# A change to a kernel

A Trainium2 kernel in Tile. Each change is traced through the code before it is run; then its result is given, and at the end why.

## The inputs

From the reference program:

~~~python
D_MODEL = 1024
BATCH = 1
SEQ = 256
DEPTH = 1
DEC_BATCH = 1
DEC_SEQ = 2048
PAST_LEN = 128
EPS = 1e-6
POOL_WINDOWS = (2, 4, 8, 16)
POOL_GROUPS = len(POOL_WINDOWS)
POOL_WIDTH = D_MODEL
POOL_GDIM = POOL_WIDTH // POOL_GROUPS
FOUR_GROUPS = 4
FOUR_WIDTH = D_MODEL // 2
FOUR_GDIM = FOUR_WIDTH // FOUR_GROUPS
ATTN_HEADS = 4
ATTN_WIDTH = D_MODEL // 2
HEAD_DIM = ATTN_WIDTH // ATTN_HEADS
N_MEM = 256
N_BRANCH = 3
IN_SPLITS = (POOL_WIDTH, POOL_WIDTH, FOUR_WIDTH, FOUR_WIDTH, ATTN_WIDTH, ATTN_WIDTH, N_BRANCH * D_MODEL)
IN_WIDTH = sum(IN_SPLITS)
kernel_name = "gated_pool_fourier_memxattn_encoder"
_drawn_inputs = setup_inputs
def setup_inputs(seed: int = 0) -> dict:
    key = jax.random.key(seed)
    ks = jax.random.split(key, 20)
    f32 = jnp.float32
    nrm = lambda k, shp, s: jax.random.normal(k, shp, f32) * s
    return {
        'x_prompt': nrm(ks[0], (BATCH, SEQ, D_MODEL), 1.0),
        'x_sample': nrm(ks[1], (DEC_BATCH, DEC_SEQ, D_MODEL), 1.0),
        'mem_prompt': nrm(ks[2], (BATCH, N_MEM, D_MODEL), 1.0),
        'mem_sample': nrm(ks[3], (DEC_BATCH, N_MEM, D_MODEL), 1.0),
        'norm_in': 1.0 + nrm(ks[4], (DEPTH, D_MODEL), 0.05),
        'norm_mem': 1.0 + nrm(ks[5], (DEPTH, D_MODEL), 0.05),
        'w_in': nrm(ks[6], (DEPTH, D_MODEL, IN_WIDTH), D_MODEL ** -0.5),
        'w_pool_grp': nrm(ks[7], (DEPTH, POOL_GROUPS, POOL_GDIM, POOL_GDIM), POOL_GDIM ** -0.5),
        'pool_scale': 1.0 + nrm(ks[8], (DEPTH, POOL_WIDTH), 0.05),
        'w_four_grp': nrm(ks[9], (DEPTH, FOUR_GROUPS, FOUR_GDIM, FOUR_GDIM), FOUR_GDIM ** -0.5),
        'w_kv': nrm(ks[10], (DEPTH, D_MODEL, 2 * ATTN_WIDTH), D_MODEL ** -0.5),
        'w_pool_out': nrm(ks[11], (DEPTH, POOL_WIDTH, D_MODEL), POOL_WIDTH ** -0.5),
        'w_four_out': nrm(ks[12], (DEPTH, FOUR_WIDTH, D_MODEL), FOUR_WIDTH ** -0.5),
        'w_attn_out': nrm(ks[13], (DEPTH, ATTN_WIDTH, D_MODEL), ATTN_WIDTH ** -0.5),
        'b_gate': nrm(ks[14], (DEPTH, N_BRANCH * D_MODEL), 0.1),
        'w_o': nrm(ks[15], (DEPTH, D_MODEL, D_MODEL), D_MODEL ** -0.5),
        'norm_f': 1.0 + nrm(ks[16], (D_MODEL,), 0.05),
    }
def setup_inputs(seed=0):
    import zlib
    import numpy as np
    out = dict(_drawn_inputs(seed))
    spreads = {}
    factors = {'norm_mem': 8.0, 'pool_scale': 4.466, 'b_gate': 4.364}
    for name, (base, spread) in spreads.items():
        noise = np.random.default_rng([zlib.crc32(name.encode()), seed]).standard_normal(out[name].shape)
        drawn = base * np.exp(spread * noise) if base else spread * noise
        out[name] = __import__('jax').numpy.asarray(drawn.astype(out[name].dtype))
    for name, factor in factors.items():
        out[name] = (out[name] * factor).astype(out[name].dtype)
    return out
~~~

## The kernel

This version passes the check below. Parts that the changes do not touch are left out, as marked.

~~~python
import math
from contextlib import ExitStack
import numpy as np
import concourse.bass as bass
import concourse.tile as tile
from concourse import mybir
from concourse.masks import make_identity
from concourse._compat import with_exitstack
F32 = mybir.dt.float32
F32R = mybir.dt.float32r
AF = mybir.ActivationFunctionType
ALU = mybir.AluOpType
AX = mybir.AxisListType
P = 128
D = 1024
SP_, SS = 256, 2048
T = SP_ + SS
NB = 3
TB = T // NB
H = TB // 2
# ... lines 21 to 24 left out
PV0, PG0, FV0, FG0, Q0, AG0, MG0 = 0, 1024, 2048, 2560, 3072, 3584, 4096
@with_exitstack
def tile_hybrid_encoder(
    ctx: ExitStack,
    tc: tile.TileContext,
    x_prompt, x_sample, mem_prompt, mem_sample, norm_in, norm_mem, w_in, w_pool, pool_scale,
# ... lines 31 to 33 left out
):
    nc = tc.nc
    left = dict(side="left")
    right = dict(side="right")
    perm = tc.alloc_tile_pool(name="perm", bufs=1, **left)
    psum = tc.alloc_tile_pool(name="psum", bufs=4, space=bass.MemoryType.PSUM)
    dram = tc.alloc_tile_pool(name="dram", bufs=1, space=bass.MemoryType.DRAM)
# ... lines 41 to 46 left out
    def temp(name):
        return perm.tile([P, D], F32, tag="temp", name=name, bufs=7)
    def col(name, k=1):
        return perm.tile([P, 4], F32, tag="col", name=name, bufs=16)[:, :k]
    wp_d = dram.tile([D, D], F32, tag="wp", name="wp_d")
    xr_d = dram.tile([6, P, 2048], F32, tag="xr", name="xr_d")
    xq_d = dram.tile([9, P, 7, D], F32R, tag="xq", name="xq_d")
    q_d = dram.tile([4, P, 2, T], F32R, tag="qd", name="q_d")
    zb_d = dram.tile([4, P, 2, T], F32R, tag="zbd", name="zb_d")
    za_d = dram.tile([8, P, 2, T], F32R, tag="zad", name="za_d")
    ag_d = dram.tile([4, P, T], F32, tag="agd", name="ag_d")
# ... lines 58 to 60 left out
    ms_d = dram.tile([2, D, 512], F32R, tag="ms", name="ms_d")
    kv_d = dram.tile([2, 4, P, D], F32R, tag="kv", name="kv_d")
# ... lines 63 to 78 left out
    def split(hi, lo, src):
        nc.scalar.copy(hi, src)
        nc.vector.tensor_sub(lo, src, hi.bitcast(F32))
    class Stream:
# ... lines 83 to 86 left out
        def add(self, ap, width=D):
            self.src.append((ap, width))
            return len(self.src) - 1
        def load_upto(self, i):
            while self.loaded <= min(i, (self.limit or len(self.src)) - 1):
# ... lines 92 to 95 left out
                if len(ap.shape) == 3:
                    v = v.rearrange("p (a b) -> p a b", a=ap.shape[1])
# ... lines 98 to 100 left out
        def raw(self, i):
            self.load_upto(i)
            self.split_n = max(self.split_n, i + 1)
            return self.raws.pop(i)
        def split_upto(self, i):
            while self.split_n <= min(i, (self.limit or len(self.src)) - 1):
# ... lines 107 to 109 left out
                if k in self.alloc:
                    hl = self.alloc[k](k)
                else:
                    hl = hl_tile(f"hl{k}")
                t = self.raws.pop(k)
                split(hl[:, 0, :width], hl[:, 1, :width], t[:, :width])
                self.hls[k] = hl
                self.split_n += 1
                self.load_upto(k + 4)
        def get(self, i):
            self.split_upto(i + 2)
            return self.hls.pop(i)
    st = Stream()
    ring = {"extra": None, "raw": 0, "hl": 0}
    def raw_tile(name):
        ring["raw"] += 1
        if ring["extra"] and ring["raw"] % 5 == 0:
            return ring["extra"].tile([P, D], F32, tag="raw", name=name)
        return perm.tile([P, D], F32, tag="raw", name=name, bufs=4)
    def hl_tile(name):
        ring["hl"] += 1
        if ring["extra"] and ring["hl"] % 5 in (0, 3):
            return ring["extra"].tile([P, 2, D], F32R, tag="hl", name=name, bufs=2)
        return perm.tile([P, 2, D], F32R, tag="hl", name=name, bufs=3)
# ... lines 134 to 138 left out
    e_pv[0].append(st.add(w_in[0:P, PV0:PV0 + 512], 512))
    e_wp = [st.add(w_pool[0:512, :].rearrange("(a p) f -> p a f", p=P))]
    for d in range(1, 8):
        e_pv[0].append(st.add(w_in[d * P:(d + 1) * P, PV0:PV0 + 512], 512))
        if d >= 6:
            e_fv.append(st.add(ftile(w_in, FV0 + (d - 6) * P)))
    e_fv += [st.add(ftile(w_in, FV0 + g * P)) for g in (2, 3)]
    for ci in range(1, len(chunks)):
        for j in range(2):
            e_tok["x", ci, j] = st.add(x_rows(2 * chunks[ci] + j))
        if ci in MEM_AT:
            e_tok["m", ci, 0] = st.add(m_rows(MEM_AT[ci]))
    e_four = st.add(w_four.rearrange("(g p) f -> p g f", p=P), 512)
    e_wp.append(st.add(w_pool[512:1024, :].rearrange("(a p) f -> p a f", p=P)))
    for d in range(8):
        e_pv[1].append(st.add(w_in[d * P:(d + 1) * P, PV0 + 512:PV0 + D], 512))
    e_v = [st.add(w_kv[256 * i:256 * (i + 1), 512:1024].rearrange("(a p) f -> p a f", p=P)) for i in range(4)]
# ... lines 156 to 163 stand in the diff
                  for c in range(4)]
    e_pair = [[[st.add(ftile(w, c0)) for w, c0, _, _ in pr] for pr in pairs] for _ in range(NB)]
    n_pair = len(st.src)
    eb = []
    for b in range(NB):
        e = {"ya": []}
        e["yb"] = [st.add(ftile(w_four_out, c * P), 512) for c in range(8)]
        e["yc"] = [st.add(ftile(w_attn_out, c * P), 512) for c in range(8)]
        e["ya"] = [st.add(ftile(w_pool_out, c * P)) for c in range(8)]
        e["wo"] = [[st.add(w_o[d * P:(d + 1) * P, :]) for d in range(8)]
                   for _ in range(2)]
        eb.append(e)
    def rms_r(ss, k, nm):
        ms, sd, y, t, r = (col(f"{nm}_{q}", k) for q in ("ms", "sd", "y", "t", "r"))
        nc.vector.tensor_scalar(out=ms, in0=ss, scalar1=1.0 / D, scalar2=EPS, op0=ALU.mult, op1=ALU.add)
# ... lines 179 to 198 left out
    fvw = lf.tile([P, 4, 2, D], F32R, tag="fvw", name="fvw")
    lx = tc.alloc_tile_pool(name="lx", bufs=2, **left)
# ... lines 201 to 204 left out
    def bcast(name, src):
        t = temp(name)
        nc.scalar.dma_start(t, bass.AP(src.tensor, src.offset, [[0, P], [1, D]]))
        return t
    def fold_w(h):
        t = st.raw(e_wp[h])
        split(wpl_t[:, 0], wpl_t[:, 1], t.rearrange("p (a b) -> p a b", a=4))
        st.load_upto(e_wp[h] + 4)
    def fold_tr(h, d):
        i = e_pv[h][d]
        src = st.raw(i)
# ... lines 216 to 218 left out
        hl = hl_tile(f"pvT{h}_{d}")
        split(hl[:, 0, :512], hl[:, 1, :512], ps[:, 0, :])
        st.load_upto(i + 4)
        return hl
    def fold_mm(h, d, hl):
        ps = mm_tile(f"pfold{h}_{d}")
        for g in range(2):
            for k in range(2):
                i = 2 * g + k
                for s, (a, c) in enumerate(SPLITS):
                    nc.tensor.matmul(ps[:, 0, g * 256:(g + 1) * 256], lhsT=hl[:, a, i * P:(i + 1) * P],
                                     rhs=wpl_t[:, c, i, :], start=(k == 0 and s == 0), stop=(k == 1 and s == 2))
        out = temp(f"wfold{h}_{d}")
# ... lines 232 to 234 left out
    def prep(kind, ci, j, t=None):
# ... lines 236 to 239 left out
        nm = f"{kind}{ci}_{j}"
        ss = col(f"ss{nm}")
        xn = temp(f"xn{nm}")
        nc.scalar.activation(xn, t, AF.Square, accum_out=ss)
        r = rms_r(ss, 1, f"r{nm}")
# ... lines 245 to 249 left out
    def prep_all(ci):
        out = [prep("x", ci, 0), prep("x", ci, 1)]
        if ci in MEM_AT:
            out.append(prep("m", ci, 0))
        return out
    def transpose8(xn, nm):
        ps = mm_tile(f"pxt{nm}")
# ... lines 257 to 259 left out
    def spill(dst, a, t, c0, n):
        nc.gpsimd.dma_start(dst[a].rearrange("(d p) t -> p d t", p=P)[:, :, c0:c0 + n], t)
    V, G = nc.vector, nc.gpsimd
    def x_sums(x, ta, tb):
        x11, x21, x12, x22 = x
        V.tensor_sub(ta[:, 0], x12, x11)
        V.tensor_sub(ta[:, 1], x22, ta[:, 0])
        V.tensor_sub(tb[:, 0], x22, x12)
        V.tensor_sub(tb[:, 1], x21, ta[:, 1])
    def quarters(src):
        return [src[j][:, 4 * h:4 * h + 4, :].rearrange("p d t -> p (d t)") for j in range(2) for h in range(2)]
    def trans(ci, xn):
        c = chunks[ci]
        xc = lx.tile([P, 2, 2, 2, 512], F32R, tag="xc", name=f"xc{ci}")
        src = []
        for j in range(2):
            ps = transpose8(xn[j], f"{ci}_{j}")
            r = temp(f"xr{ci}_{j}")
            nc.scalar.copy(r, ps.rearrange("p d t -> p (d t)"))
            src.append(r.rearrange("p (d t) -> p d t", d=8))
            v = ps.rearrange("p (h d) t -> p h (d t)", h=2)
            split(xc[:, j, :, 0, :], xc[:, j, :, 1, :], v)
# ... lines 282 to 295 stand in the diff
        hl = hl_tile(f"mhl{ci}").rearrange("p a (d t) -> p a d t", d=8)
        split(hl[:, 0], hl[:, 1], transpose8(xn, f"m{ci}"))
        for a in range(2):
            spill(ms_d, a, hl[:, a], mt * P, P)
    def fv_mm(hl, ps, groups):
        for g in groups:
            o = flat(ps)[:, g * 256:(g + 1) * 256]
            for d in range(8):
                for s, (a, b) in enumerate(SPLITS):
                    nc.tensor.matmul(o, lhsT=fvw[:, g, a, d * P:(d + 1) * P], rhs=hl[:, :, d // 4, b, (d % 4) * P:(d % 4 + 1) * P],
# ... lines 306 to 324 left out
    hl = fold_tr(0, 0)
    fold_w(0)
    x0 = []
    for j in range(2):
        x0.append(temp(f"x0_{j}"))
# ... lines 330 to 332 left out
    def load_fvw(g):
        t = st.raw(e_fv[g])
        split(fvw[:, g, 0, :], fvw[:, g, 1, :], t)
        st.load_upto(e_fv[g] + 4)
    for d in range(8):
        nxt = fold_tr(0, d + 1) if d < 7 else None
        fold_mm(0, d, hl)
        hl = nxt
        if d in (1, 2):
            xn.append(prep("x", 0, d - 1, x0[d - 1]))
# ... lines 343 to 346 left out
    def make_csw(cs):
        t = st.raw(e_four)
        w4 = hl_tile("w4")
        split(w4[:, 0, :512], w4[:, 1, :512], t[:, :512])
        st.load_upto(e_four + 4)
        ps = mm_tile("pcsw")
        for q in range(2):
            for s, (a, c) in enumerate(SPLITS):
# ... lines 355 to 358 left out
    hl = trans(0, xn)
# ... lines 360 to 363 left out
    for ci in range(nchunk):
        ps = mm_tile(f"pfv{ci}")
        fv_mm(hl, ps, (0, 1))
# ... lines 367 to 375 left out
        fv_mm(hl, ps, (2, 3))
        fv_post(chunks[ci], ps)
        if ci == nchunk - 3:
            cs = perm.tile([P, 2, 2, P], F32R, tag="temp", name="cs", bufs=7)
# ... lines 380 to 383 left out
        if ci >= 1 and tabs:
            t, src = tabs.pop(0)
            nc.gpsimd.dma_start(t, src)
        hl = nhl
# ... lines 388 to 396 left out
    def leaf_odd(g):
        e, o = fe[:, g, :], fo[:, g, :]
        lo = lq.tile([P, D], F32, tag="hodd", name=f"hodd{g}", bufs=2)
# ... lines 400 to 402 left out
        (V if g == 0 else G).tensor_add(v[:, 1, :, ::-1], o[:, 1:513].rearrange("p (m q) -> p m q", q=2),
                                        o[:, 1023:511:-1].rearrange("p (m q) -> p m q", q=2))
        return lo
    def leaf_even(g):
# ... lines 407 to 413 left out
        le = lq.tile([P, D], F32, tag="heven", name=f"heven{g}", bufs=2)
# ... lines 415 to 417 left out
        V.tensor_add(v[:, 0], mq(E[:, 0:256]), mq(E[:, 512:256:-1]))
        V.tensor_sub(v[:, 1], mq(E[:, 0:256]), mq(E[:, 512:256:-1]))
        V.tensor_sub(v[:, 2], mq(E[:, 516:772]), mq(E[:, 1028:772:-1]))
        V.tensor_add(v[:, 3, :, ::-1], mq(E[:, 517:773]), mq(E[:, 1027:771:-1]))
# ... lines 422 to 430 left out
    def u_step(g, lv, sel, nm):
        ps = mm_tile(f"pu_{nm}{g}")
        n = len(sel)
        for i, q in enumerate(sel):
            nc.tensor.matmul(flat(ps)[:, i * P:(i + 1) * P], lhsT=lv[:, i * P:(i + 1) * P],
                             rhs=csw[:, q, g * P:(g + 1) * P], start=True, stop=True)
        src = flat(ps)[:, :n * P]
        if nm == "m":
            u = lq.tile([P, 384], F32, tag="um", name=f"um{g}", bufs=2)
            nc.scalar.copy(u, src)
        elif nm == "e":
            u = lq.tile([P, D], F32, tag="ue", name=f"ue{g}", bufs=2)
            nc.scalar.copy(u, src)
        else:
            u = hl_tile(f"u_{nm}{g}")
            split(u[:, 0, :], u[:, 1, :], src)
        return u
    def dft(o, terms):
        n = len(terms)
        for i, (u, k, t, j) in enumerate(terms):
            for s, (a, c) in enumerate(SPLITS):
                nc.tensor.matmul(o, lhsT=u[:, a, k * P:(k + 1) * P], rhs=t[:, j, c, :],
                                 start=(i == 0 and s == 0), stop=(i == n - 1 and s == 2))
    def dft_odd(g, u):
        ps = mm_tile(f"pdo{g}")
        for h, t in enumerate((podd, qodd)):
# ... lines 457 to 459 left out
    def comb_odd(g, ps):
        pc, f = temp(f"pco{g}"), temp(f"fo{g}")
        x = lq.tile([P, 2, 2, 257], F32, tag="x", name=f"xo{g}", bufs=2)
        pc3 = pc[:, :512].rearrange("p (h j) -> p h j", h=2)
        ps3 = ps[:, 1, :].rearrange("p (h j) -> p h j", h=2)
        nc.scalar.copy(pc[:, :512], ps[:, 0, :])
        V.tensor_add(x[:, 0, :, :256], pc3, ps3)
        V.tensor_sub(x[:, 1, :, :256], pc3, ps3)
        v = f.rearrange("p (s j) -> p s j", s=2)
        V.tensor_sub(v[:, :, 0:256], x[:, :, 0, :256], x[:, :, 1, :256])
        V.tensor_add(v[:, ::-1, 511:255:-1], x[:, :, 0, :256], x[:, :, 1, :256])
        nc.sync.dma_start(fo_d[g * P:(g + 1) * P, :], f)
    def dft_even(g, u, um):
        pe, po, pm = mm_tile(f"pee{g}"), mm_tile(f"peo{g}"), mm_tile(f"pem{g}")
        for q, ps in enumerate((pe, po)):
# ... lines 475 to 485 left out
    def comb_even(g, pe, po, pm):
        pc, f = temp(f"pce{g}"), temp(f"fe{g}")
        x = lq.tile([P, 2, 2, 257], F32, tag="x", name=f"xe{g}", bufs=2)
        pc3 = pc[:, :514].rearrange("p (h j) -> p h j", h=2)
        nc.scalar.copy(pc3, pe[:, :, :257])
        V.tensor_add(x[:, 0], pc3, po[:, :, :257])
        V.tensor_sub(x[:, 1], pc3, po[:, :, :257])
        v = f.rearrange("p (s i t) -> p s i t", s=2, t=2)
        V.tensor_sub(v[:, :, 0:128, 0], x[:, :, 0, 0:128], x[:, :, 1, 0:128])
        V.tensor_add(v[:, ::-1, 255:127:-1, 0], x[:, :, 0, 1:129], x[:, :, 1, 1:129])
        V.tensor_sub(v[:, :, 0:128, 1], x[:, :, 0, 129:257], x[:, :, 1, 129:257])
        V.tensor_add(v[:, ::-1, 255:127:-1, 1], x[:, :, 0, 129:257], x[:, :, 1, 129:257])
        nc.sync.dma_start(fe_d[g * P:(g + 1) * P, :], f)
        pr = temp(f"pcp{g}")
        nc.scalar.copy(pr[:, 0:128], pm[:, 0, :128])
        nc.scalar.copy(pr[:, 256:257], pm[:, 0, 128:129])
        V.tensor_sub(pr[:, 128:256], pr[:, 0:128], pm[:, 1, :128])
        V.tensor_add(pr[:, 383:256:-1], pr[:, 1:128], pm[:, 1, 1:128])
        nc.sync.dma_start(fp_d[g * P:(g + 1) * P, :], pr[:, 128:384])
    hl = fold_tr(1, 0)
    ho = he = hm = uo = None
    for d in range(8):
        nxt = fold_tr(1, d + 1) if d < 7 else None
        fold_mm(1, d, hl)
        hl = nxt
# ... lines 511 to 524 left out
        if g < 3:
            load_mn(mn_t[g], g)
        if g < 2:
            ho = leaf_odd(g + 2)
        pe = dft_even(g, ue, um)
        if g < 3:
            ue, um = u_step(g + 1, he, CSE, "e"), u_step(g + 1, hm, (0, 0, 1), "m")
        comb_even(g, *pe)
        if g < 2:
            he, hm = leaf_even(g + 2)
# ... lines 535 to 541 stand in the diff
        xop[o] = t
        fill_xop(b, o)
# ... lines 544 to 555 stand in the diff
    for i in range(4):
        w = st.get(e_v[i])
        for k in range(2):
            d = 2 * i + k
            for m in range(4):
                for s, (a, c) in enumerate(SPLITS):
# ... lines 562 to 568 stand in the diff
        for a in range(2):
            for m in range(2):
                nc.gpsimd.dma_start(
                    kv_d[r, :, :, 512 + a * 256 + m * P:512 + a * 256 + (m + 1) * P].rearrange("h p c -> p h c"),
                    hl[:, a, m * 512:(m + 1) * 512].rearrange("p (h c) -> p h c", h=4))
    for h in range(4):
        w = st.get(e_k[h])
        ps = mm_tile(f"pk{h}")
        for d in range(8):
            for s, (a, c) in enumerate(SPLITS):
                nc.tensor.matmul(ps[:, 0, :], lhsT=w[:, a, d * P:(d + 1) * P], rhs=mn(c, d),
                                 start=(d == 0 and s == 0), stop=(d == 7 and s == 2))
        kt = lmb.tile([P, 2, 512], F32R, tag="kt", name=f"kt{h}", bufs=2)
        split(kt[:, 0, :], kt[:, 1, :], ps[:, 0, :])
# ... lines 583 to 590 stand in the diff
    la = tc.alloc_tile_pool(name="la", bufs=1, reuse_waits="tile", **left)
    psg = tc.alloc_tile_pool(name="psg", bufs=1, space=bass.MemoryType.PSUM, reuse_waits="tile")
    def ld_tile(pool, name, bufs):
        return pool.tile([P, 800], F32, tag="ld", name=name, bufs=bufs)
    def half_tile(name):
        return la.tile([P, 2, 512], F32R, tag="half", name=name, bufs=2)
    for t in (ld_tile(la, "ld_", 2), half_tile("half_")):
        del t
    ring.update(extra=la, raw=0, hl=0)
# ... lines 600 to 607 stand in the diff
        if not halves:
            t = hl_tile(name).rearrange("p h (a f) -> p h a f", a=2)
            halves.extend((t[:, 0], t[:, 1]))
        return halves.pop(0)
    UW = 784
    def temp_half(name):
        return perm.tile([P, 2, 512], F32R, tag="temp", name=name, bufs=7)
    def z_store(dst, src, b, nm, tile_of=half_tile):
        for hf in range(2):
            t = tile_of(f"{nm}_{hf}")
# ... lines 618 to 623 stand in the diff
            nc.gpsimd.dma_start(t[:, 0:256], fp_d[rows, :])
            nc.gpsimd.dma_start(t[:, 256:512], fe_d[rows, 0:256])
            nc.gpsimd.dma_start(t[:, 512:768], fo_d[rows, 0:256])
        else:
            i0 = 256 + H * (b - 1)
            nc.gpsimd.dma_start(t[:, 0:H], fe_d[rows, i0:i0 + H])
            nc.gpsimd.dma_start(t[:, H:2 * H], fo_d[rows, i0:i0 + H])
    def gate_four(o, f, b):
        if b == 0:
            parts = ((slice(0, 256), slice(0, 256)), (slice(256, TB, 2), slice(256, 512)),
                     (slice(257, TB, 2), slice(512, 768)))
        else:
            parts = ((slice(0, TB, 2), slice(0, H)), (slice(1, TB, 2), slice(H, 2 * H)))
        for so, sf in parts:
            V.tensor_mul(o[:, so], o[:, so], f[:, sf])
    class Pair:
        def __init__(self, b, i):
            self.b, self.i, self.nm = b, i, f"{b}_{i}"
            self.kinds = [pr[2:] for pr in pairs[i]]
            self.ps, self.ops, self.w = {}, {}, None
            self.out = None
        def raws(self):
            if self.w is None:
                i0, i1 = e_pair[self.b][self.i]
                r0, r1 = st.raw(i0), st.raw(i1)
                self.w = {"A11": r0[:, :512], "A12": r0[:, 512:], "A21": r1[:, :512], "A22": r1[:, 512:]}
            return self.w
        def prep(self, op):
            w = self.raws()
            if op == "S3":
                self.tb = temp(f"tb{self.nm}")
                w["S3"], w["S4"] = self.tb[:, :512], self.tb[:, 512:]
                V.tensor_sub(w["S3"], w["A11"], w["A21"])
            elif op == "S2":
                self.ta = temp(f"ta{self.nm}")
                w["S1"], w["S2"] = self.ta[:, :512], self.ta[:, 512:]
                V.tensor_add(w["S1"], w["A21"], w["A22"])
                V.tensor_sub(w["S2"], w["S1"], w["A11"])
            elif op == "S4":
                V.tensor_sub(w["S4"], w["A12"], w["S2"])
            t = w_half(f"w{op}_{self.nm}")
            split(t[:, 0, :], t[:, 1, :], w[op])
            self.ops[op] = t
            if op == "A22":
                st.load_upto(e_pair[self.b][self.i][1] + 5)
        def mm(self, p):
            tag, op, xo, first = PROD[p]
            if first:
                self.ps[tag] = psg.tile([P, 512], F32, tag=f"g{tag}", name=f"g{tag}_{self.nm}",
                                        bufs=2 if tag == "y" else 3)
            o = self.ps[tag][:, :384]
            w, x = self.ops.pop(op), xop[xo]
            for d in range(4):
                for s, (a, c) in enumerate(SPLITS):
# ... lines 678 to 680 left out
        def keep(self, nm):
            t = la.tile([P, 384], F32, tag="keep", name=f"{nm}_{self.nm}", bufs=5)
            nc.scalar.copy(t, self.ps["x"][:, :384])
            return t
        def act(self, k, out, src):
            _, _, kind, idx = pairs[self.i][k]
            if kind in FUNC:
                bias = vecT[:, idx:idx + 1] if kind == "g" else 0.0
                nc.scalar.activation(out, src, FUNC[kind], bias=bias)
            elif out is not src:
                nc.scalar.copy(out, src)
        def store(self, k):
# ... lines 693 to 702 stand in the diff
            def v(ap):
                return ap[:, :384].rearrange("p (c t) -> p c t", c=3)
            if self.out is None:
# ... lines 706 to 715 stand in the diff
            elif p == 5:
# ... lines 717 to 722 stand in the diff
                if pairs[self.i][0][2] in FUNC:
                    self.act(0, o0[:, :, 0, :], o0[:, :, 0, :])
                self.store(0)
            elif p == 4:
                V.tensor_add(o1[:, :, 0, :], v(self.u2), v(self.ps["z"]))
                if pairs[self.i][1][2] in FUNC:
# ... lines 729 to 746 stand in the diff
            nc.gpsimd.memset(U[:, 0:8], 0.0)
            nc.gpsimd.memset(U[:, 264:272], 0.0)
            nc.gpsimd.dma_start(U[:, 8:264], pv_d[c][:, 0:256])
            nc.gpsimd.dma_start(U[:, 272:792], pv_d[c][:, 256:776])
        else:
            n = min(T, TB * (b + 1) + HALO) - (TB * b - HALO)
            if n < UW:
# ... lines 754 to 780 stand in the diff
    seq = []
    for b in range(NB):
        pr = plist[b]
        seq += [(q, p) for p in ALONE for q in pr[:2]]
        for n in range(2, NP - 2):
            seq += [(pr[n + dn], p) for dn, p in ORDER if n + dn >= 2]
        tail = [(pr[NP - 3], 3), (pr[NP - 3], 4)]
        for p in ALONE:
            seq += [(q, p) for q in pr[NP - 2:]]
            if tail:
                seq.append(tail.pop(0))
    last_use = {}
# ... lines 793 to 817 stand in the diff
    psum = tc.alloc_tile_pool(name="psum2", bufs=4, space=bass.MemoryType.PSUM, reuse_waits="tile")
    ring["extra"] = None
    lb = tc.alloc_tile_pool(name="lb", bufs=1, reuse_waits="tile", **left)
    nf = lb.tile([P, D], F32, tag="nf", name="nf")
    lw = tc.alloc_tile_pool(name="lw", bufs=1, reuse_waits="tile", **left)
    rz = tc.alloc_tile_pool(name="rz", bufs=1, reuse_waits="tile", **right)
    st.limit = None
    def zt(k, name):
        return rz.tile([P, 2, TB], F32R, tag=f"z{k}", name=name, bufs=(4, 4, 5)[k])
    def load_z(k, name, src, b, eng=nc.gpsimd):
        t = zt(k, name)
        eng.dma_start(t.bitcast(F32), src[:, :, b * TB:(b + 1) * TB].bitcast(F32))
        return t
    def load_zb(b, eng=nc.gpsimd):
        return [load_z(0, f"zb{b}_{g}", zb_d[g], b, eng) for g in range(4)]
    def v2(ap):
        return ap.rearrange("p (a b) -> p a b", a=2)
    def z_split(z, src):
        split(z[:, 0, :], z[:, 1, :], src)
    def load_cols(src, name, b):
        t = ld_tile(lw, name, 5)
        nc.sync.dma_start(t[:, :TB], src[:, b * TB:(b + 1) * TB])
        return t
    ZC = ((0, H), (H, H))
    def proj(i, rhs, nd, nm):
        w = st.get(i)
        ps = mm_tile(nm)
        for d in range(nd):
            for s, (a, c) in enumerate(SPLITS):
                for j, (c0, n) in enumerate(ZC):
# ... lines 848 to 852 left out
    class Attention:
        def __init__(self, b):
            self.b = b
            self.k, self.v, self.q, self.sm, self.pT, self.zc = {}, {}, {}, {}, {}, {}
            self.sg = {}
# ... lines 858 to 861 left out
        def load(self, h):
            b = self.b
            for r in self.reqs():
                t = lw.tile([P, 2, 256], F32R, tag="k", name=f"k{b}_{h}_{r}", bufs=4)
                nc.gpsimd.dma_start(t, kv_d[r, h, :, 0:512].rearrange("p (a m) -> p a m", a=2))
                self.k[h, r] = t
        def load_v(self, h):
            b = self.b
            for r in self.reqs():
                t = lw.tile([P, 2, 2, P], F32R, tag="v", name=f"v{b}_{h}_{r}", bufs=4)
                nc.gpsimd.dma_start(t, kv_d[r, h, :, 512:1024].rearrange("p (a m c) -> p a m c", a=2, m=2))
                self.v[h, r] = t
        def load_q(self, h, eng=nc.gpsimd):
            self.q[h] = load_z(2, f"q{self.b}_{h}", q_d[h], self.b, eng)
        def scores(self, h):
            b, q = self.b, self.q.pop(h)
            for hf in range(2):
                ps = mm_tile(f"ps{b}_{h}_{hf}")
                for t in range(3):
                    tt = 3 * hf + t
                    for s, (a, c) in enumerate(SPLITS):
# ... lines 883 to 889 left out
                pe = temp(f"pe{b}_{h}_{hf}")
# ... lines 891 to 898 left out
        def turn(self, h):
            b = self.b
            for hf in range(2):
                ps = mm_tile(f"pt{b}_{h}_{hf}")
                pe = self.sm.pop((h, hf))
                for m in range(2):
                    for t in range(3):
                        nc.tensor.transpose(ps[:, m, t * P:(t + 1) * P],
                                            pe[:, t * 256 + m * P:t * 256 + (m + 1) * P], ident)
                z = zt(2, f"pT{b}_{h}_{hf}")
                split(v2(z[:, 0, :]), v2(z[:, 1, :]), ps[:, :, :H])
                self.pT[h, hf] = z
        def values(self, h):
            b = self.b
            sg = self.sg.pop(h)
            ps = mm_tile(f"po{b}_{h}")
            for hf in range(2):
                z = self.pT.pop((h, hf))
                segs = ((0, 256, 0), (256, 128, 1)) if (b == 0 and hf == 0) else ((0, H, 1),)
                for c0, n, r in segs:
                    for m in range(2):
                        for s, (a, c) in enumerate(SPLITS):
                            nc.tensor.matmul(ps[:, hf, c0:c0 + n], lhsT=self.v[h, r][:, a, m, :],
                                             rhs=z[:, c, m * H + c0:m * H + c0 + n],
                                             start=(m == 0 and s == 0), stop=(m == 1 and s == 2))
            nc.vector.tensor_mul(v2(sg[:, :TB]), v2(sg[:, :TB]), ps[:, :, :H])
# ... lines 925 to 941 stand in the diff
    at.load(0)
    at.load_q(0, nc.sync)
    nc.scalar.dma_start(nf, bass.AP(norm_f.tensor, norm_f.offset, [[0, P], [1, D]]))
    for b in range(NB):
        e = eb[b]
        last = b == NB - 1
        class Loads:
            def __init__(self, todo, ahead):
                self.todo, self.ahead, self.done = todo, ahead, []
            def get(self, i):
                while len(self.done) <= min(i + self.ahead, len(self.todo) - 1):
                    k = len(self.done)
                    self.done.append(self.todo[k](k))
                return self.done[i]
        def gates(k, ahead=3):
            return Loads([lambda c, k=k, b=b: load_cols(g_d[8 * k + c], f"g{k}_{b}_{c}", b) for c in range(8)], ahead)
        lg = gates(1, 2)
        if b == 0:
            lg.get(0)
            partial = None
        for c in range(8):
            sg = lg.get(c)
            ps = proj(e["yb"][c], y_rhs(zb), 4, f"pyb{b}_{c}")
# ... lines 965 to 972 stand in the diff
            nc.vector.tensor_add(partial[:, c, :], partial[:, c, :], sg[:, :TB])
        lg = gates(2)
        for c in range(8):
            za[c] = load_z(0 if c < 4 else 2, f"za{b}_{c}", za_d[c], b)
        for c in range(8):
            sg = lg.get(c)
            merge(c, sg, proj(e["yc"][c], y_rhs(at.zc), 4, f"pyc{b}_{c}"))
        m = {}
        lg = gates(0, 1)
        for c in range(8):
            sg = lg.get(c)
            merge(c, sg, proj(e["ya"][c], y_rhs(za), 8, f"pya{b}_{c}"))
            m[c] = zt(1 if c < 4 else 2, f"m{b}_{c}")
# ... lines 986 to 992 stand in the diff
            at.load(0)
            at.load_q(0)
        if last:
            lw.release()
            rw = tc.alloc_tile_pool(name="rw", bufs=1, reuse_waits="tile", **left)
            for i in e["wo"][0][2:]:
                st.alloc[i] = lambda k: rw.tile([P, 2, D], F32R, tag="wo", name=f"wo{k}", bufs=6)
        def load_x(t):
            x = temp(f"xr{t}")
# ... lines 1002 to 1010 left out
        def o_post(t, h, ps, eng):
            nc.vector.tensor_add(h, h, flat(ps))
            junk = temp(f"hq{t}")
# ... lines 1014 to 1019 left out
        for gr in range(2):
            tts = [6 * b + 3 * gr + t for t in range(3)]
            xt = [load_x(t) for t in tts]
            if last and gr == 1:
                for t, h in zip(tts[:2], xt):
# ... lines 1025 to 1028 left out
                t, h = tts[2], xt[2]
                junk = temp(f"hq{t}")
# ... lines 1031 to 1048 left out
            for d in range(8):
                w = st.get(e["wo"][gr][d])
                wres.append(w)
                for t in range(3):
                    o_mm(tts[t], ps[t], d, w)
            for t in range(3):
                o_post(tts[t], xt[t], ps[t], nc.gpsimd)
# ... lines 1056 to 1068 left out
def _table(fn, ns, ks, scale, width=None):
# ... lines 1070 to 1072 left out
    if width is not None and width > t.shape[1]:
        t = np.concatenate([t, np.zeros((t.shape[0], width - t.shape[1]))], 1)
    r = -t.shape[0] % P
    if r:
        t = np.concatenate([t, np.zeros((r, t.shape[1]))], 0)
    s = _split12(t).reshape(2, -1, P, t.shape[1])
# ... lines 1079 to 1119 left out
        half = wd // 2
# ... lines 1121 to 1128 left out
_SHAPES = {
    "x_prompt": (SP_, D), "x_sample": (SS, D), "mem_prompt": (256, D), "mem_sample": (256, D),
    "norm_in": (D,), "norm_mem": (D,), "w_in": (D, 7168), "w_pool_grp": (D, 256), "pool_scale": (D,),
    "w_four_grp": (512, P), "w_kv": (D, D), "w_pool_out": (D, D), "w_four_out": (512, D),
    "w_attn_out": (512, D), "b_gate": (3072,), "w_o": (D, D), "norm_f": (D,),
}
_CONSTS = ["t_cs", "t_podd", "t_qodd", "t_evn", "t_p44x", "t_pp", "t_pq", "t_edge"]
_OUTS = [(SP_, D), (SS, D)]
def kernel(**inputs):
    import concourse.bacc as _bacc
    from concourse.bass_utils import run_bass_kernel_spmd as _run
# ... lines 1140 to 1142 left out
    for name in list(_SHAPES) + _CONSTS:
# ... lines 1144 to 1146 left out
        args.append(nc.dram_tensor(f"in_{name}_dram", a.shape, mybir.dt.from_np(a.dtype), kind="ExternalInput").ap())
    for i, shape in enumerate(_OUTS):
        args.append(nc.dram_tensor(f"out_{i}_dram", shape, F32, kind="ExternalOutput").ap())
    with tile.TileContext(nc, schedule_with_timeline_sim=True) as tc:
        with tc.manual_schedule(engines={mybir.EngineType.Pool}):
# ... lines 1152 to 1154 left out
    return y[0].reshape(1, SP_, D), y[1].reshape(1, SS, D)
~~~

## The check

Each version is built for the chip and then run in the instruction-level simulator with its race detector on. The run must end, and the outputs must be finite and agree with the reference within bounds. A version can fail by a data race, a semaphore race, a deadlock, NaN or inf, wrong values, a read of memory that it has not written, or a refusal by the build. The simulator fills memory that was never written with NaN and refuses most reads of bytes that still belong to an earlier tile. Tile gives a tile its slot at its first write; tiles of one tag take their slots in the order in which the code first writes them, while other ready work may be reordered; a deadlock over slots is found when the kernel is built.

## Change 1, to the kernel above

~~~diff
--- before.py
+++ after.py
@@ -156,8 +156,8 @@
     e_k = [st.add(ftile(w_kv, h * P)) for h in range(4)]
     st.limit = len(st.src)
     pairs = [((wp_d, c * P, "pv", c), (wp_d, (c + 4) * P, "pv", c + 4)) for c in range(4)]
+    pairs += [((w_in, FG0 + g * P, "fg", g), (w_in, FG0 + (g + 2) * P, "fg", g + 2)) for g in range(2)]
     pairs += [((w_in, PG0 + c * P, "pg", c), (w_in, PG0 + (c + 4) * P, "pg", c + 4)) for c in range(4)]
-    pairs += [((w_in, FG0 + g * P, "fg", g), (w_in, FG0 + (g + 2) * P, "fg", g + 2)) for g in range(2)]
     pairs += [((w_in, Q0 + h * P, "q", h), (w_in, AG0 + h * P, "ag", h)) for h in range(4)]
     for k in (1, 2, 0):
         pairs += [((w_in, MG0 + 1024 * k + c * P, "g", 8 * k + c), (w_in, MG0 + 1024 * k + (c + 4) * P, "g", 8 * k + c + 4))
@@ -282,14 +282,14 @@
             if c >= 3:
                 nc.gpsimd.dma_start(xr_d[c - 3][:, j * D:(j + 1) * D], r)
         if c < 3:
-            nc.gpsimd.dma_start(xq_d[c][:, 0:2, :], xc[:, 0].rearrange("p h a f -> p h (a f)"))
-            nc.gpsimd.dma_start(xq_d[c][:, 2, :], xc[:, 1, 1].rearrange("p a f -> p (a f)"))
+            nc.gpsimd.dma_start(xq_d[c][:, 0:3:2, :], xc[:, 0].rearrange("p h a f -> p h (a f)"))
+            nc.gpsimd.dma_start(xq_d[c][:, 1, :], xc[:, 1, 1].rearrange("p a f -> p (a f)"))
             ts = [temp(f"xt{ci}_{k}").rearrange("p (o f) -> p o f", o=2) for k in range(2)]
             x_sums(quarters(src), *ts)
             for k in range(2):
                 hl = hl_tile(f"xth{ci}_{k}").rearrange("p o (a f) -> p o a f", a=2)
                 split(hl[:, :, 0, :], hl[:, :, 1, :], ts[k])
-                nc.gpsimd.dma_start(xq_d[c][:, 3 + 2 * k:5 + 2 * k, :], hl.rearrange("p o a f -> p o (a f)"))
+                nc.gpsimd.dma_start(xq_d[c][:, 3 + k:6 + k:2, :], hl.rearrange("p o a f -> p o (a f)"))
         return xc
     def trans_mem(ci, xn):
         mt = MEM_AT[ci]
@@ -535,7 +535,7 @@
     lq.release()
     rp.release()
     rx = tc.alloc_tile_pool(name="rx", bufs=1, reuse_waits="tile", **right)
-    XOPS = (0, 5, 4, 1, 3, 2, 6)
+    XOPS = (0, 4, 5, 2, 3, 1, 6)
     xop = {}
     def load_xop(b, o):
         t = rx.tile([P, 3, 2, 4, P], F32R, tag=f"xo{o}", name=f"xo{b}_{o}")
@@ -544,12 +544,15 @@
     def fill_xop(b, o):
         nc.gpsimd.dma_start(xop[o].rearrange("p c a d t -> p c (a d t)"),
                             xq_d[3 * b:3 * b + 3].rearrange("c p o f -> p c o f")[:, :, o, :])
-    for o in XOPS:
-        xop[o] = rx.tile([P, 3, 2, 4, P], F32R, tag=f"xo{o}", name=f"xo0_{o}")
+    def fill_all():
+        for o in XOPS:
+            xop[o] = rx.tile([P, 3, 2, 4, P], F32R, tag=f"xo{o}", name=f"xo0_{o}")
+            fill_xop(0, o)
     lmb = tc.alloc_tile_pool(name="lmb", bufs=1, reuse_waits="tile", **left)
     for i in range(3, 4):
         mn_t.append(lmb.tile([P, 2, 2, 512], F32R, tag=f"mn{i}", name=f"mn{i}"))
         load_mn(mn_t[i], i)
+    fill_all()
     def mn(c, d):
         return mn_t[d // 2][:, c, d % 2, :]
     pv = [mm_tile("pv0"), mm_tile("pv1")]
@@ -562,7 +565,6 @@
                     nc.tensor.matmul(pv[m // 2][:, m % 2, :], lhsT=mn(a, d)[:, m * P:(m + 1) * P],
                                      rhs=w[:, c, k * 512:(k + 1) * 512],
                                      start=(d == 0 and s == 0), stop=(d == 7 and s == 2))
-        fill_xop(0, XOPS[i])
     for r in range(2):
         hl = lmb.tile([P, 2, D], F32R, tag="vhl", name=f"vhl{r}", bufs=1)
         split(hl[:, 0, :], hl[:, 1, :], flat(pv[r]))
@@ -583,8 +585,6 @@
         for r in range(2):
             nc.gpsimd.dma_start(kv_d[r, h, :, 0:512].rearrange("p (a m) -> p a m", a=2),
                                 kt[:, :, r * 256:(r + 1) * 256])
-        if h < 3:
-            fill_xop(0, XOPS[4 + h])
     lmb.release()
     lm.release()
     psum.release()
@@ -600,8 +600,8 @@
     st.limit = n_pair
     DST = {"ag": ag_d, "pv": pv_d, "pg": pg_d, "g": g_d}
     FUNC = {"ag": AF.Silu, "fg": AF.Silu, "pg": AF.Silu, "g": AF.Sigmoid}
-    PROD = {1: ("x", "A11", 0, True), 6: ("x", "S2", 4, False), 5: ("x", "S1", 3, False), 3: ("x", "S4", 2, False),
-            2: ("y", "A12", 1, True), 7: ("z", "S3", 5, True), 4: ("z", "A22", 6, False)}
+    PROD = {1: ("x", "A11", 0, True), 6: ("x", "S2", 5, False), 5: ("x", "S1", 3, False), 3: ("x", "S4", 1, False),
+            2: ("y", "A12", 2, True), 7: ("z", "S3", 4, True), 4: ("z", "A22", 6, False)}
     ORDER = ((0, 1), (0, 7), (-1, 3), (0, 6), (-1, 4), (0, 2), (0, 5))
     halves = []
     def w_half(name):
@@ -618,6 +618,7 @@
             split(t[:, 0, :H], t[:, 1, :H], src[:, hf * H:(hf + 1) * H])
             c0 = b * TB + hf * H
             nc.gpsimd.dma_start(dst[:, :, c0:c0 + H], t[:, :, :H])
+            yield 0.3, 1
     def load_four(t, g, b):
         rows = slice(g * P, (g + 1) * P)
         if b == 0:
@@ -693,10 +694,12 @@
             _, _, kind, idx = pairs[self.i][k]
             b, o = self.b, self.out[k].rearrange("p c j t -> p (c j t)")
             if kind == "q":
-                z_store(q_d[idx], o, b, f"qs{self.nm}")
+                for _ in z_store(q_d[idx], o, b, f"qs{self.nm}"):
+                    pass
             elif kind == "fg":
                 gate_four(o, self.four[k], b)
-                z_store(zb_d[idx], o, b, f"zs{self.nm}_{k}")
+                for _ in z_store(zb_d[idx], o, b, f"zs{self.nm}_{k}"):
+                    pass
             else:
                 nc.gpsimd.dma_start(DST[kind][idx][:, b * TB:(b + 1) * TB], o)
         def post(self, p):
@@ -706,10 +709,6 @@
                 self.out = [la.tile([P, 3, 2, P], F32, tag="out", name=f"out{k}_{self.nm}", bufs=4) for k in range(2)]
             o0, o1 = self.out
             if p == 1:
-                if self.kinds[0][0] == "fg":
-                    self.four = [ld_tile(la, f"four{k}_{self.nm}", 2) for k in range(2)]
-                    for k in range(2):
-                        load_four(self.four[k], self.kinds[k][1], self.b)
                 self.s1 = self.keep("s1")
             elif p == 6:
                 self.u2 = self.keep("u2")
@@ -717,6 +716,10 @@
                 u4 = self.keep("u4")
                 V.tensor_add(o1[:, :, 1, :], v(u4), v(self.ps["z"]))
             elif p == 2:
+                if self.kinds[0][0] == "fg":
+                    self.four = [ld_tile(la, f"four{k}_{self.nm}", 2) for k in range(2)]
+                    for k in range(2):
+                        load_four(self.four[k], self.kinds[k][1], self.b)
                 V.tensor_add(o0[:, :, 0, :], v(self.s1), v(self.ps["y"]))
             elif p == 3:
                 self.act(0, o0[:, :, 1, :], v(self.ps["x"]))
@@ -729,18 +732,26 @@
                     self.act(1, o1, o1)
                 self.store(1)
     def x_prep(c):
-        src = []
-        for j in range(2):
-            t = temp(f"xl{c}_{j}")
-            nc.gpsimd.dma_start(t, xr_d[c - 3][:, j * D:(j + 1) * D])
-            src.append(t.rearrange("p (d t) -> p d t", d=8))
-        x = quarters(src)
-        ts = [temp(f"xt{c}_{k}").rearrange("p (o f) -> p o f", o=2) for k in range(2)]
-        x_sums(x, *ts)
-        for o, v in enumerate((x[0], x[1], x[3], ts[0][:, 0], ts[0][:, 1], ts[1][:, 0], ts[1][:, 1])):
-            hl = half_tile(f"xp{c}_{o}")
-            split(hl[:, 0, :], hl[:, 1, :], v)
-            nc.gpsimd.dma_start(xq_d[c][:, o, :], hl.rearrange("p a f -> p (a f)"))
+        for e in range(2):
+            x = temp(f"xl{c}_{e}").rearrange("p (o f) -> p o f", o=4)
+            src = xr_d[c - 3].rearrange("p (j h e f) -> p j h e f", j=2, h=2, e=2)
+            nc.gpsimd.dma_start(x[:, 0:2, :], src[:, :, 0, e, :])
+            nc.gpsimd.dma_start(x[:, 2:4, :], src[:, ::-1, 1, e, :])
+            yield 0, 3
+            t = temp(f"xt{c}_{e}").rearrange("p (o f) -> p o f", o=4)
+            V.tensor_sub(t[:, 0:2], x[:, 1:3], x[:, 0:2])
+            yield 0.3, 0
+            V.tensor_sub(t[:, 2], x[:, 2], t[:, 0])
+            V.tensor_sub(t[:, 3], x[:, 3], t[:, 2])
+            yield 0.35, 0
+            dst = xq_d[c].rearrange("p o (a e f) -> p o a e f", a=2, e=2)
+            for o, v in ((0, x[:, 0:1]), (1, x[:, 2:4]), (3, t[:, 0:2]), (5, t[:, 2:4])):
+                n = v.shape[1]
+                hl = half_tile(f"xp{c}_{e}_{o}").rearrange("p o (a f) -> p o a f", a=2)[:, :n]
+                split(hl[:, :, 0, :], hl[:, :, 1, :], v)
+                for q in range(n):
+                    nc.gpsimd.dma_start(dst[:, o + q, :, e, :], hl[:, q])
+                yield 0.3, 1
     def pooling(pool, bufs, store, b, c):
         U, sg = ld_tile(pool, f"U{b}_{c}", bufs), ld_tile(pool, f"pgl{b}_{c}", bufs)
         if b == 0:
@@ -754,27 +765,32 @@
                 nc.gpsimd.memset(U[:, n:UW], 0.0)
             nc.gpsimd.dma_start(U[:, 0:n], pv_d[c][:, TB * b - HALO:TB * b - HALO + n])
         nc.gpsimd.dma_start(sg[:, :TB], pg_d[c][:, b * TB:(b + 1) * TB])
+        yield 0, 4
         uw = 792 if b == 0 else UW
         g = c // 2
         w = 2 << g
         psc = vecT[:, 24 + c:25 + c]
         s = temp(f"s2_{b}_{c}")
         V.tensor_add(s[:, 1:uw], U[:, 0:uw - 1], U[:, 1:uw])
+        yield 0.47, 0
         sh = 1
         for lvl in range(g):
             sn = temp(f"s{4 << lvl}_{b}_{c}")
             V.tensor_add(sn[:, 2 * sh:uw - 2 * sh], s[:, sh:uw - 3 * sh], s[:, 3 * sh:uw - sh])
             s = sn
             sh *= 2
+            yield 0.47, 0
         edges = {0: ((8, 0), (256, 1), (272, 0)), 1: (), 2: ((768, 1),)}[b]
         for j0, side in edges:
             V.tensor_mul(s[:, j0:j0 + 8], s[:, j0:j0 + 8], edge[:, g, side, :])
         V.scalar_tensor_tensor(out=s[:, 8:uw - 8], in0=s[:, 8:uw - 8], scalar=1.0 / w, in1=U[:, 8:uw - 8],
                                op0=ALU.mult, op1=ALU.subtract)
+        yield 0.5, 0
         for o0, s0, n in (((0, 8, 256), (256, 272, 512)) if b == 0 else ((0, 8, TB),)):
             V.scalar_tensor_tensor(out=sg[:, o0:o0 + n], in0=s[:, s0:s0 + n], scalar=psc,
                                    in1=sg[:, o0:o0 + n], op0=ALU.mult, op1=ALU.mult)
-        store(sg[:, :TB])
+        yield 0.47, 0
+        yield from store(sg[:, :TB])
     ALONE = (1, 7, 6, 2, 5, 3, 4)
     NP = len(pairs)
     plist = [[Pair(b, i) for i in range(NP)] for b in range(NB)]
@@ -793,25 +809,46 @@
     for k, (q, p) in enumerate(seq):
         last_use[q.b, PROD[p][2]] = k
     POOL_C = (0, 6, 1, 7, 2, 4, 3, 5)
+    def beside(b, i):
+        todo = []
+        if b > 0 and i == 6:
+            todo += [pooling(la, 2, lambda v, c=c: z_store(za_d[c], v, b - 1, f"za{b - 1}_{c}"), b - 1, c) for c in POOL_C]
+        if b + 1 < NB and i == 2:
+            todo += [x_prep(3 * (b + 1) + k) for k in range(3)]
+        return [[0, t] for t in todo]
+    side, debt = [], 0.0
+    OWN = {"A11": 0.3, "S3": 0.6, "S2": 0.95, "S4": 0.6, "A22": 0.3, "A12": 0.3, "S1": 0.3}
     AHEAD = 8
-    with tc.manual_schedule(engines={mybir.EngineType.PE}):
-        for k in range(-AHEAD, len(seq)):
+    hand = {getattr(mybir.EngineType, e) for e in ("PE", "DVE", "Activation")}
+    with tc.manual_schedule(engines=hand):
+        for k in range(-AHEAD, len(seq) + 1):
+            if k > 0:
+                q, p = seq[k - 1]
+                q.post(p)
+                if p in (5, 2, 4):
+                    debt += 0.27
             if k + AHEAD < len(seq):
                 q, p = seq[k + AHEAD]
                 q.prep(PROD[p][1])
-            if k < 0:
+                debt += OWN[PROD[p][1]]
+            if k < 0 or k == len(seq):
                 continue
             q, p = seq[k]
             q.mm(p)
-            q.post(p)
-            if p == 5 and q.b + 1 < NB and q.i in (6, 12, 18):
-                x_prep(3 * (q.b + 1) + (6, 12, 18).index(q.i))
-            if p == 5 and q.b > 0 and 5 <= q.i < 20 and q.i % 2:
-                c = POOL_C[(q.i - 5) // 2]
-                pooling(la, 2, lambda v, b=q.b - 1, c=c: z_store(za_d[c], v, b, f"za{b}_{c}"), q.b - 1, c)
+            if p == 1:
+                side += beside(q.b, q.i)
+            debt = max(0.0, debt - 1.0)
+            while side and debt < 0.8 and side[0][0] <= k:
+                try:
+                    cost, wait = next(side[0][1])
+                    debt += cost
+                    side[0][0] = k + wait + 1 if wait else k
+                except StopIteration:
+                    side.pop(0)
             o = PROD[p][2]
             if q.b + 1 < NB and last_use[q.b, o] == k:
                 load_xop(q.b + 1, o)
+    assert not side, len(side)
     la.release()
     psg.release()
     rx.release()
@@ -925,17 +962,17 @@
             self.zc[h] = zt(1, f"zc{b}_{h}")
             z_split(self.zc[h], sg[:, :TB])
         def step(self, i):
-            if 1 <= i - 1 < 5:
-                self.values(i - 2)
-            if 0 <= i - 1 < 4:
-                self.turn(i - 1)
-                self.load_v(i - 1)
-                self.sg[i - 1] = load_cols(ag_d[i - 1], f"agl{self.b}_{i - 1}", self.b)
             if 0 <= i < 4:
                 self.scores(i)
                 if i + 1 < 4:
                     self.load(i + 1)
                     self.load_q(i + 1)
+            if 0 <= i - 2 < 4:
+                self.turn(i - 2)
+                self.load_v(i - 2)
+                self.sg[i - 2] = load_cols(ag_d[i - 2], f"agl{self.b}_{i - 2}", self.b)
+            if 0 <= i - 3 < 4:
+                self.values(i - 3)
     at = Attention(0)
     st.load_upto(eb[0]["yb"][3])
     zb = load_zb(0, nc.sync)
@@ -965,8 +1002,7 @@
             if c == 0:
                 partial = lw.tile([P, 8, TB], F32, tag="partial", name=f"partial{b}")
             nc.vector.tensor_mul(v2(partial[:, c, :]), v2(sg[:, :TB]), ps[:, :, :H])
-            if 1 <= c < 7:
-                at.step(c - 1)
+            at.step(c)
         za = {}
         def merge(c, sg, ps):
             nc.vector.tensor_mul(v2(sg[:, :TB]), v2(sg[:, :TB]), ps[:, :, :H])
@@ -986,7 +1022,9 @@
             z_split(m[c], partial[:, c, :])
             if c % 2 and not last:
                 pc = 4 * b + c // 2
-                pooling(lw, 5, lambda v, c=pc: z_store(za_d[c], v, NB - 1, f"za{NB - 1}_{c}", temp_half), NB - 1, pc)
+                for _ in pooling(lw, 5, lambda v, c=pc: z_store(za_d[c], v, NB - 1, f"za{NB - 1}_{c}", temp_half),
+                                 NB - 1, pc):
+                    pass
         if not last:
             zb = load_zb(b + 1)
             at = Attention(b + 1)
~~~

### Trace

1. The diff, hunk by hunk.
 - `pairs`: the two "fg" pairs move from indices 8, 9 to 4, 5. "pg" becomes 6–9. `NP` stays 26.
 - `trans`: the slots of `xq_d[c]` are renumbered.
 - `XOPS` is reordered. `fill_all` replaces the spread fills of the `rx` tiles `xo{o}`.
 - `PROD`: new operand indices for S2, S4, A12, S3.
 - `z_store` becomes a generator. `store` drains it.
 - `load_four` (tag "ld", 2 slots) moves from p == 1 to p == 2.
 - `x_prep` is rewritten with tags "temp" (7) and "half" (2).
 - `pooling` becomes a generator.
 - Main loop: DVE and Activation join PE under manual order, `post` is delayed by one index, and a `side` queue has a cost budget.
 - `Attention.step`: new staging, called for c = 0..7. The last pooling is drained in place.

2. Slot meaning. `quarters` gives j0h0, j0h1, j1h0, j1h1, unpacked as x11, x21, x12, x22. `x_sums` gives ta0 = x12−x11, ta1 = x22−ta0, tb0 = x22−x12, tb1 = x21−ta1. Old slots 0..6 were x11, x21, x22, ta0, ta1, tb0, tb1, so old `PROD` paired A11:x11, S2:ta1, S1:ta0, S4:x22, A12:x21, S3:tb0, A22:tb1. New `PROD` therefore demands 0 x11, 1 x22, 2 x21, 3 ta0, 4 tb0, 5 ta1, 6 tb1.
 New `trans`: `0:3:2` takes x11, x21 into 0, 2. Slot 1 takes `xc[:, 1, 1]`, x22. `3 + k:6 + k:2` gives 3, 5 for ta and 4, 6 for tb. All seven agree.

3. Does `x_prep` fill the same slots? A row of 2048 viewed as (j h e f) leaves f = 256. `x[:, 0:2]` is j = 0, 1 at h = 0: x11, x12. `src[:, ::-1, 1, e, :]` is x22, then x21. `x[:, 1:3] - x[:, 0:2]` gives x12−x11 = ta0 and x22−x12 = tb0. `t[:, 2]` is x22−ta0 = ta1, and `t[:, 3]` is x21−ta1 = tb1. The tuple sends x11 to 0, x22/x21 to 1/2, ta0/tb0 to 3/4, ta1/tb1 to 5/6.
 Destination (a e f): 2·2·256 = 1024, where a is hi/lo and (e f) the 512 columns, as `trans` lays it out. For n = 1 only half of the half tile is written, and only `hl[:, 0]` is sent. The reversed step lies on a DRAM dimension of a DMA; the Trainium skill names no ban on it. Shapes are [128, 2, 256] on both sides.

4. Is `xq_d` written before `load_xop` reads it? One block has 14 + 5 + 21·7 + 16 = 182 steps. Pair 2's p = 1 is step 14. One half of `x_prep` waits 4 steps, then four splits of 2 steps each: about 12. A chunk takes about 24, three chunks 72–78, so they end near step 86–92. The earliest last use of an operand is among the two last pairs, from about step 166. The read is traced after all writes, and Tile orders them on the DRAM tile.

5. `fill_all`: the DMAs read `xq_d[0:3]`, whose seven slots step 2 shows written. Each `xo{o}` tile is first written by its own fill, long before `mm`. The `rx` slots wait on tiles traced before `rp.release()`, so nothing later is needed.

6. The manual order. At index k the trace is post(k−1), prep(k+8), mm(k), side. `w_half` has 5 hl tiles, 10 halves; prep of op k+8 with an even index reuses the halves of ops k−2 and k−1, whose mm is traced already. The final `k == len(seq)` posts the last product. PSUM tags see post(k−1) before mm(k), as before. Raws: at the tail, pair 25's second raw takes the slot of pair 23's first, freed by (23, 3), traced before (25, 7). "temp": at most 4 from pairs, plus 2 from a side task, against 7.

7. Can "ld" (two slots) deadlock between `four` and pooling's U, sg? Two cases arise, since DVE is now in trace order.
 Case one: pooling holds U and sg when `load_four` comes. `gate_four` would then stand on DVE ahead of the pooling op that frees U, a real cycle. It needs leftover pooling at post of (4, 2). In block 1 pooling follows `x_prep`, from step 86–92. Each task waits 5 steps, then computes 1.44 + 0.47g against a net budget of about 0.4 a step, then 4 steps of stores: about 11–15. The sum of g is 12, so eight tasks take roughly 100–107 steps and end near 186–199. Block 2's post of (4, 2) is at 182 + 32 = 214. That leaves about 15 steps. `side` is empty there.

8. Case two: block 2 appends pooling at (6, 1), step 40, while pair 5's `four` tiles live. The U DMA waits on `gate_four` at post (5, 3), step 43, and the sg DMA on post (5, 4), step 45. Does DVE need anything queued on Pool behind U before then? `z_store` of pair 5's output 0 takes two half slots whose earlier DMAs were queued before U. `gate_four` of output 1 precedes its own splits. Pooling's first DVE op comes after `yield 0, 4`, at step 45, behind `q.post(p)` of (5, 4). Pool unblocks with no cycle. Pair 4's and pair 5's `four` do not overlap: (4, 4) is posted before (5, 2), which is what the move to p == 2 secures.

9. Pooling data. At (6, 1) pairs 0–3 of block b have been stored, so the halo of `pv_d` exists, and `pg_d` of b−1 is complete. In block 2 pooling runs from 40 to about 145, below 182, so `assert not side` holds. `beside` binds c by default and b as its parameter; `yield from store` receives a generator; each plain call of `z_store` or `pooling` is drained by a for loop.

10. `Attention.step`: step 2 runs scores(2) then turn(0): `pe` temps of three heads, 6 of 7. Tag k: two heads × two requests = 4 of 4, since load(i+1) follows scores(i). Tag v: load_v(1) before values(0), 4 of 4. Tag z2: two heads of pT, 4 of 5; q3 with pT of head 0 is 3. "ld" in `lw`: three gate columns plus one, or two plus two, 4 of 5. values(3) falls at c = 6, before `at.zc` is read. The softmax lines are left out; any further temp there cannot be seen.

11. Weighing. The operand permutation closes in both producers, `trans` and `x_prep`, and in `PROD`. The riskiest new access is pooling's U on the two "ld" slots beside `four`. `yield 0, 4` together with `if b > 0 and i == 6` closes it in block 2, and the budget count closes the carry-over with about 15 steps to spare. The remaining risk is that carry-over or an unseen temp, which would show as a deadlock at build. The forecast is a pass.

Verdict before the run: it passes the check (chance of passing: 78 in 100).

### Result

The version passed the check. It also gave the right result on a Trainium2 chip.

## Why change 1 passed

A near version deadlocked:

~~~text
DeadlockException: Deadlock detected!
Tile raw70_4112 (needed by I-4113, InstDMACopy from kernel.py::98) is waiting for a slot of tag 'raw' of pool 'la' (bufs=1); all of that tag's slots are held by raw65_3626.
Tile raw67_3792 (needed by I-3793, InstDMACopy from kernel.py::98) is waiting for a slot of tag 'raw' of pool 'perm' (bufs=4); all of that tag's slots are held by raw62_3475, raw63_3477, raw64_3624, raw66_3790.
Tile zs0_4_0_1_3783 (needed by I-3784, InstTensorCopy from kernel.py::80) is waiting for a slot of tag 'half' of pool 'la' (bufs=2); all of that tag's slots are held by xp3_1_3_3752, zs0_4_0_0_3779.
[cut]
~~~

From that version to this one:

~~~diff
--- before.py
+++ after.py
@@ -710,8 +710,4 @@
             o0, o1 = self.out
             if p == 1:
-                if self.kinds[0][0] == "fg":
-                    self.four = [ld_tile(la, f"four{k}_{self.nm}", 2) for k in range(2)]
-                    for k in range(2):
-                        load_four(self.four[k], self.kinds[k][1], self.b)
                 self.s1 = self.keep("s1")
             elif p == 6:
@@ -721,4 +717,8 @@
                 V.tensor_add(o1[:, :, 1, :], v(u4), v(self.ps["z"]))
             elif p == 2:
+                if self.kinds[0][0] == "fg":
+                    self.four = [ld_tile(la, f"four{k}_{self.nm}", 2) for k in range(2)]
+                    for k in range(2):
+                        load_four(self.four[k], self.kinds[k][1], self.b)
                 V.tensor_add(o0[:, :, 0, :], v(self.s1), v(self.ps["y"]))
             elif p == 3:
~~~

The tightest place is the pair of "ld" slots that hold `self.four`. `ORDER` puts (5, 1) ahead of (4, 3) and (4, 4), but (5, 2) after both.

In the near version the loads stood under `if p == 1:`. At post (5, 1) Pool, in manual order, therefore met `load_four` for pair 5 while pair 4 still held both slots, to be freed by `gate_four` at posts (4, 3) and (4, 4). The DMAs of `x_prep` queued behind it could not leave.

The message shows the far side: `zs0_4_0_1` waits for tag 'half', held by `xp3_1_3` and `zs0_4_0_0`. With DVE and Activation also in `hand`, that split stands ahead of `gate_four` for pair 4's second output, which would free Pool. The cut message does not print Pool's order, so this link is likely; the waits on 'raw' are likely downstream.

Under `elif p == 2:` pair 4's gates precede pair 5's loads in the trace, so the cycle cannot close. The earlier kernel loaded at p == 1 too, but `x_prep` ran whole after p == 5 of pairs 6, 12, 18, leaving both "half" slots to pair 8's stores, and DVE was not hand-ordered. The rule comes from code and message: a hand-ordered queue must not wait for a slot whose release needs something behind it.

The trace in hindsight. Step 8 decided it: "(4, 4) is posted before (5, 2), which is what the move to p == 2 secures". That is the difference between the two versions.

The 182 steps a block, post (4, 2) of block 2 at 214 (counted from the start of block 1), and posts (5, 3) and (5, 4) at 43 and 45 recount correctly.

Step 8 tests the "half" slots only against pooling in block 2; the contest with `x_prep` in block 0, where the near version stuck, is not run through. Step 7's end near 186–199 is an estimate from the cost budget. Step 10 rests partly on left-out lines (`reqs`, the softmax). The pass settles the doubt about a deadlock from carried-over pooling or unseen temps for this build.

To carry over. When a change puts more engines in hand order and interleaves new tasks on a shared small tag, check for each slot-waiting DMA on the ordered Pool queue that the instruction freeing the slot needs no DMA queued behind it.
